# A change to a kernel

A Trainium2 kernel in raw Bass. Each change is traced through the code before it is run; then its result is given, and at the end why.

## The inputs

From the reference program:

~~~python
D_MODEL = 1024
BATCH = 1
SEQ = 512
DEPTH = 2
GRID_W = 64
CTX_LEN = 256
EPS = 1e-6
F_GROUPS = 4
F_GROUP_DIM = D_MODEL // 16
F_WIDTH = F_GROUPS * F_GROUP_DIM
M_HEADS = 4
M_HEAD_DIM = 3 * D_MODEL // 32
M_WIDTH = M_HEADS * M_HEAD_DIM
M_CHUNK = 64
K_CONV = 5
A_HEADS = 4
A_NOPE = 64
A_ROPE = 32
A_V = 3 * D_MODEL // 32
A_WIDTH = A_HEADS * A_V
Q_LORA = D_MODEL // 4
KV_LORA = D_MODEL // 8
Q_BLOCK = 128
ROPE_THETA = 10000.0
MLP_HIDDEN = 4 * D_MODEL
IN_WIDTHS = (F_WIDTH, M_WIDTH, M_WIDTH, M_WIDTH, M_WIDTH, 4 * M_HEADS, Q_LORA, KV_LORA, A_ROPE)
IN_WIDTH = F_WIDTH + 4 * M_WIDTH + 4 * M_HEADS + Q_LORA + KV_LORA + A_ROPE
MIX_WIDTH = F_WIDTH + M_WIDTH + A_WIDTH
N_META = 16
MIX_WIDTH_2 = D_MODEL
FOX_WIDTH = MIX_WIDTH_2 // 2
RET_WIDTH = MIX_WIDTH_2 - FOX_WIDTH
FOX_HEAD_DIM = 64
FOX_HEADS = FOX_WIDTH // FOX_HEAD_DIM
RET_HEADS = 4
RET_HEAD_DIM = RET_WIDTH // RET_HEADS
D_FF = -(-8 * D_MODEL // (3 * 256)) * 256
BLOCK_Q = 128
RET_CHUNK = 128
def setup_inputs(seed=0):
    out = dict(first_inputs(seed))
    for name, value in second_inputs(seed + 1).items():
        if name != "x":
            out[name + "_2"] = value
    return out
def setup_inputs(seed=0):
    import zlib
    import numpy as np
    out = dict(_drawn_inputs(seed))
    spreads = {}
    factors = {'g_norm1': 7.477,
     'g_norm2': 2.779,
     'g_mlstm': 8.0,
     'g_q_norm': 8.0,
     'g_kv_norm': 8.0,
     'ret_gn_2': 4.704,
     'ffn_norm_2': 2.848}
    for name, (base, spread) in spreads.items():
        noise = np.random.default_rng([zlib.crc32(name.encode()), seed]).standard_normal(out[name].shape)
        drawn = base * np.exp(spread * noise) if base else spread * noise
        out[name] = __import__('jax').numpy.asarray(drawn.astype(out[name].dtype))
    for name, factor in factors.items():
        out[name] = (out[name] * factor).astype(out[name].dtype)
    return out
~~~

## The kernel

This version passes the check below. Parts that the changes do not touch are left out, as marked.

~~~python
from contextlib import ExitStack, contextmanager
import numpy as np
import concourse.bass as bass
from concourse import mybir
F32 = mybir.dt.float32
F32R = mybir.dt.float32r
ALU = mybir.AluOpType
ACT = mybir.ActivationFunctionType
AX = mybir.AxisListType
P = 128
D = 1024
KT = D // P
# ... lines 13 to 77 left out
        self.sem, self.base = sem, 0
    def at(self, n):
        return self.base + n
# ... lines 81 to 109 left out
        self.ps = ctx.enter_context(nc.psum_tensor("ps", [P, 8, 512], F32))
# ... lines 111 to 252 left out
        self.arena, self.at = tensor, start
# ... lines 254 to 264 left out
class Modulation:
    def __init__(self, core, l, first, count, ring, rows, lead=0):
        self.core, self.l, self.first, self.count, self.lead = core, l, first, count, lead
# ... lines 268 to 274 left out
        core, g = self.core, self.base + i
# ... lines 276 to 298 left out
        core, g = self.core, self.base + i
# ... lines 300 to 312 left out
    def finish(self, dve):
        core, v, l = self.core, self.core.nc.vector, self.l
        step = Steps(dve, self.steps)
        b0, b1 = self.first, self.first + self.count - self.lead
        dve.wait_ge(core.mod_done, 2 * (self.base + self.count))
        b = core.param[:, P_BMOD + l * MOD_BLOCKS + b0:P_BMOD + l * MOD_BLOCKS + b1]
        mod = core.mod[:].rearrange("p s k c -> p (s k) c")[:, b0:b1, :]
        step(v.tensor_tensor(mod, core.mod_sum[:, b0 + self.lead:b1 + self.lead, :], b[:, :, None].to_broadcast([P, b1 - b0, 2]), ALU.add))
        for n, (g, scale) in enumerate(((P_G1, 1), (P_G2, 4))):
            if b0 <= scale * KT < b1:
                gn = core.param[:, g + l * KT:g + (l + 1) * KT]
                step(v.scalar_tensor_tensor(core.gain[:, n, :, :], core.mod[:, scale, :, :], 1.0,
                                            gn[:, :, None].to_broadcast([P, KT, 2]), ALU.add, ALU.mult))
        self.n = step.n
    def finish_lead(self, dve, t, inner):
        core, n = self.core, self.lead
# ... lines 329 to 341 left out
def setup(core):
# ... lines 343 to 346 left out
    with core.space("mod_ring", [P, MOD_RING * BLOCK]) as ring, core.space("silu_rows", [P, 4, D]) as rows, \
            core.space("sq", [P, 2, ALL]) as tmp:
        mod = Modulation(core, 0, 0, MOD_FIRST, ring[:], rows[:])
        with nc.Block(no_gpsimd_drain=True) as block:
# ... lines 351 to 372 left out
            def _(dve):
# ... lines 374 to 383 left out
                mod.finish(dve)
# ... lines 385 to 391 left out
        self.core, self.tokens = core, tokens
        self.squared = core.counter("tile_squared")
    def square(self, act, tmp, m, i=None, t=0, inner=0):
        core, n = self.core, self.tokens
# ... lines 396 to 399 left out
        core, n = self.core, self.tokens
# ... lines 401 to 417 left out
        self.core, self.tokens, self.gains, self.shifts, self.groups = core, tokens, gains, shifts, groups
# ... lines 419 to 423 left out
        core = self.core
# ... lines 425 to 427 left out
        core, n, groups = self.core, self.tokens, self.groups
# ... lines 429 to 442 left out
        core, n, groups, v = self.core, self.tokens, self.groups, self.core.nc.vector
# ... lines 444 to 509 left out
def out_projection(core, h, mix, tokens, gates, groups, tmp, mod=None):
# ... lines 511 to 514 left out
    with nc.Block(no_gpsimd_drain=True) as block:
# ... lines 516 to 553 left out
        def _(dve):
# ... lines 555 to 569 left out
            if mod:
                dve.wait_ge(core.free.sem, core.free.at(BUFS + OUT_BLOCKS))
                mod.finish(dve)
# ... lines 573 to 579 left out
def squared_relu_mlp(core, norm, acts, tokens, gates, groups, mods):
# ... lines 581 to 586 left out
    with ExitStack() as ctx:
# ... lines 588 to 594 left out
        with nc.Block(no_gpsimd_drain=True) as block:
# ... lines 596 to 649 left out
            def _(dve):
# ... lines 651 to 674 left out
                if mods:
                    dve.wait_ge(core.free.sem, core.free.at(BUFS + QUARTERS * per))
                    mod.finish(dve)
# ... lines 678 to 838 left out
def fourier(core, arena, acts, mix, tokens, norm, l, mod_first, mods):
# ... lines 840 to 853 left out
    with nc.Block(no_gpsimd_drain=True) as block:
# ... lines 855 to 903 left out
        def _(dve):
# ... lines 905 to 912 left out
            if mods:
                mod.all_sums(dve)
                mod.finish(dve)
# ... lines 916 to 923 left out
def latent_attention(core, arena, acts, l, mix, ctx_queries):
# ... lines 925 to 960 left out
    turned_in = core.counter("turned_probs_copied")
# ... lines 962 to 965 left out
    with nc.Block(no_gpsimd_drain=True) as block:
# ... lines 967 to 977 left out
        def _(pe):
# ... lines 979 to 1016 left out
            def scores(u):
                h, t, s0, s1 = units[u]
                if u >= 2:
                    pe.wait_ge(expd.sem, expd.at(u - 1))
                out = core.buf(u)
                for c0 in range(s0 * P, s1 * P, 512):
                    c1 = min(c0 + 512, s1 * P)
                    last = nc.tensor.matmul(out[:, c0 - s0 * P:c1 - s0 * P], qt[0:A_QK, h, t * P:(t + 1) * P],
                                            kt[0:A_QK, h, c0:c1], start=True, stop=True)
                last.then_inc(scored.sem, 1)
            def turn(u):
                h, t, s0, s1 = units[u]
                pe.wait_ge(expd.sem, expd.at(u + 1))
                if u >= 1:
                    pe.wait_ge(turned_in.sem, turned_in.at(u))
                for s in range(s1 - s0):
                    last = nc.tensor.transpose(core.ps[:, 4 + s // 4, (s % 4) * P:(s % 4 + 1) * P],
                                               probs[:, u % 3, s * P:(s + 1) * P], core.ident(P))
                last.then_inc(turned.sem, 1)
            def weigh(u):
                h, t, s0, s1 = units[u]
                pe.wait_ge(turned_in.sem, turned_in.at(u + 1))
                if u >= 2:
                    pe.wait_ge(written.sem, written.at(u - 1))
                for s in range(s0, s1):
                    last = nc.tensor.matmul(core.ps[:, 6 + u % 2, 0:A_V],
                                            probs_t[:, u % 2, (s - s0) * P:(s - s0 + 1) * P],
                                            v[:, s, h * A_V:(h + 1) * A_V], start=s == s0, stop=s == s1 - 1)
                last.then_inc(summed_v.sem, 1)
            scores(0)
            for u in range(len(units)):
                if u + 1 < len(units):
                    scores(u + 1)
                if u:
                    weigh(u - 1)
                turn(u)
            weigh(len(units) - 1)
# ... lines 1054 to 1062 left out
        def _(act):
# ... lines 1064 to 1087 left out
            def exponents(u):
                h, t, s0, s1 = units[u]
                act.wait_ge(peak.sem, peak.at(u + 1))
                if u >= 3:
                    act.wait_ge(turned.sem, turned.at(u - 2))
                nc.scalar.activation(probs[:, u % 3, 0:(s1 - s0) * P], core.buf(u)[:, 0:(s1 - s0) * P], ACT.Exp,
                                     bias=top[:, u:u + 1], accum_out=total[:, u:u + 1]).then_inc(expd.sem, 1)
            exponents(0)
            for u, (h, t, s0, s1) in enumerate(units):
# ... lines 1097 to 1099 left out
                nc.scalar.activation(probs_t[:, u % 2, 0:(s1 - s0) * P],
                                     core.ps[:, 4:6, :].rearrange("p b n -> p (b n)")[:, 0:(s1 - s0) * P],
                                     ACT.Copy).then_inc(turned_in.sem, 1)
                if u + 1 < len(units):
                    exponents(u + 1)
# ... lines 1105 to 1110 left out
        def _(dve):
# ... lines 1112 to 1153 left out
            def finish(u):
                h, t, s0, s1 = units[u]
                dve.wait_ge(summed_v.sem, summed_v.at(u + 1))
                nc.vector.tensor_scalar(y[:, t, h * A_V:(h + 1) * A_V], core.ps[:, 6 + u % 2, 0:A_V],
                                        inv[:, u:u + 1], None, ALU.mult).then_inc(written.sem, 1)
            peak_of(0)
            for u in range(len(units)):
# ... lines 1161 to 1163 left out
                if u:
                    finish(u - 1)
                dve.wait_ge(expd.sem, expd.at(u + 1))
                step(nc.vector.reciprocal(inv[:, u:u + 1], total[:, u:u + 1]))
            finish(len(units) - 1)
# ... lines 1169 to 1171 left out
    for s, k in ((tables, 48), (lora_in, 32), (rotated, 1), (squared, 3), (summed, 2), (root, 2), (normed, 2), (qk_psum, 2 * A_HEADS + TT),
                 (qk_copied, 2 * A_HEADS + TT), (scored, n), (peak, n), (expd, n), (turned, n), (turned_in, n),
# ... lines 1174 to 1191 left out
def mlstm_inputs(core, arena, acts, l, m, acc):
# ... lines 1193 to 1204 left out
    turned_in = core.counter("values_copied")
# ... lines 1206 to 1209 left out
    act_chain, exponents = core.counter("gate_act_steps"), core.counter("gate_exponents")
# ... lines 1211 to 1215 left out
    with nc.Block(no_gpsimd_drain=True) as block:
# ... lines 1217 to 1224 left out
        def _(pe):
            def turn(n):
                pe.wait_ge(core.free.sem, core.free.at(BUFS + heads2 + n + 2))
                if n:
                    pe.wait_ge(turned_in.sem, turned_in.at(n))
                for t in range(TT):
                    last = nc.tensor.transpose(out_t[:, t * P:(t + 1) * P], flat[:, n % 2, t * P:(t + 1) * P],
                                               core.ident(P))
                last.then_inc(turned.sem, 1)
            for j in range(MLSTM_BLOCKS):
# ... lines 1235 to 1237 left out
                if j > heads2 + 1:
                    turn(j - heads2 - 2)
            turn(turns - 1)
            pe.wait_ge(turned_in.sem, turned_in.at(turns))
# ... lines 1242 to 1251 left out
        def _(act):
# ... lines 1253 to 1290 left out
            act.wait_ge(exponents.sem, exponents.at(1))
# ... lines 1292 to 1294 left out
        def _(dve):
# ... lines 1296 to 1339 left out
            def gates_end():
# ... lines 1341 to 1346 left out
                v.tensor_scalar(m.top, m.peak, -1.0, None, ALU.mult).then_inc(exponents.sem, 1)
# ... lines 1348 to 1364 left out
            for n in range(turns):
# ... lines 1366 to 1373 left out
                if n >= 3:
                    c = (n - 3) * P
                    nc.vector.tensor_copy(m.out_gate[:, :, c:c + P], by_t).then_inc(turned_in.sem, 1)
# ... lines 1377 to 1383 left out
                last.then_inc(turned_in.sem, 1)
# ... lines 1385 to 1397 left out
    exponents.close(1)
# ... lines 1399 to 1402 left out
    turned_in.close(turns)
    k_turned.close(TT)
def mlstm(core, arena, scratch, m, mix, ctx_out):
# ... lines 1406 to 1415 left out
    part, both = a(1, M_HEADS * (M_DIM + 1)), a(2, M_HEADS * (M_DIM + 1))
# ... lines 1417 to 1446 left out
    with nc.Block(no_gpsimd_drain=True) as block:
# ... lines 1448 to 1465 left out
        def _(pe):
# ... lines 1467 to 1475 left out
            def weigh(u):
                d, i, t = steps_all[u]
                n = n_out(u)
                if n >= 2:
                    pe.wait_ge(w_exp.sem, w_exp.at(n - 1))
                mask = core.const[:, C_UPPER:C_UPPER + P] if d == 0 else core.const[:, C_LOWER:C_LOWER + P]
                nc.tensor.matmul(core.ps[:, n % 2, :], core.ident(P), mask[:, None, :].to_broadcast([P, M_HEADS, P]),
                                 start=True, stop=False)
                for h in range(M_HEADS):
                    last = nc.tensor.matmul(core.ps[:, n % 2, h * P:(h + 1) * P], select[0:ROWS, d * M_HEADS + h, :],
                                            tile(m.top, t), start=False, stop=h == M_HEADS - 1)
                last.then_inc(weights_p.sem, 1)
                if n >= 2:
                    pe.wait_ge(scored.sem, scored.at(n - 1))
                for h in range(M_HEADS):
                    last = nc.tensor.matmul(core.ps[:, 2 + n % 2, h * P:(h + 1) * P], tile(m.k[0:M_DIM, h, :], t),
                                            tile(m.q[0:M_DIM, h, :], t), start=True, stop=True)
                last.then_inc(scores_p.sem, 1)
# ... lines 1494 to 1522 left out
            weigh(outs[0])
            for u in range(len(steps_all)):
                n = n_out(u)
                if u in outs and n + 1 < len(outs):
                    weigh(outs[n + 1])
# ... lines 1528 to 1658 left out
FOX_SLOT, FOX_LAST = 5, 18
# ... lines 1660 to 1662 left out
SCORE_SLOTS, SUM_SLOTS = (19, 21, 24, 28), (20, 22, 25, 29)
# ... lines 1664 to 1670 left out
def hybrid_mixers(core, arena, acts, norm, l, h_hi, h_lo):
# ... lines 1672 to 1678 left out
    y_ret, score = reuse(LT + 1, RET_HEADS * RET_DIM), reuse(LT + 1, SEQ2)
    y_fox = a(LT + 1, FOX_HEADS * FOX_DIM)
    flat = a(2, SEQ2)
    norm.tmp = flat
    fv = a(LT + 1, FOX_HEADS * FOX_DIM)
    probs = a(3, 2 * (2 * P + META))
    early = Alloc(probs.rearrange("p r n -> p (r n)"))
    lf, tmp = (early(1, SEQ2)[0:FOX_HEADS, 0, :] for _ in range(2))
    c_row = a(1, SEQ2)[0:FOX_HEADS, 0, :]
    probs_t = a(2, 6 * P)
    top, total, inv = (a(1, (LT + 1) * FOX_HEADS)[:, 0, :] for _ in range(3))
    qk = a(2 * RET_HEADS, SEQ2)
    cos, sin = a(1, SEQ2)[:, 0, :], a(1, SEQ2)[:, 0, :]
    decay = a(RET_HEADS, SEQ2)
    rv, gate = a(LT + 1, 2, RET_DIM), a(LT + 1, 2, RET_DIM)
    work = a(2, SEQ2)
    sig = a(1, SEQ2)[:, 0, :]
    gain = a(1, RET_HEADS)[:, 0, :]
    mean, var = a(RET_HEADS, LT + 1), a(RET_HEADS, LT + 1)
    sq_buf = work.rearrange("p a b -> p (a b)")[:, 0:(LT + 1) * RET_DIM].rearrange("p (t n) -> p t n", t=LT + 1)
    half = RET_DIM // 2
    ret_scale, fox_scale = float(RET_DIM) ** -0.5, float(FOX_DIM) ** -0.5
    real_keys = lambda t: (t + 1) * P if t < LT else 0
    units = []
    for p in range(MIX_HEADS):
        for t in (0, 1):
            units.append(((2 * p, 2 * p + 1), t))
        for t in (2, 3):
            units += [((2 * p,), t), ((2 * p + 1,), t)]
        units.append(((2 * p, 2 * p + 1), LT))
    n_units = len(units)
    per_pair = n_units // MIX_HEADS
    rows = lambda u: TOKEN_TILES[units[u][1]][1]
    real = lambda u: real_keys(units[u][1])
    heads_of = lambda u: enumerate(units[u][0])
    size = lambda u: len(units[u][0])
    column = lambda u: sum(len(hs) for hs, _ in units[:u])
    columns = lambda ap, u: ap[0:rows(u), column(u):column(u) + size(u)]
    slot_unit = lambda j, s: 2 * (j - FOX_SLOT) + s
    is_unit = lambda u: 0 <= u < n_units
    pairs = [(LT, 0, LAT, META), (LT, LAT, META, 0)] + [(s, s * P, LAT - s * P, 0) for s in range(LT)]
    ret_part = lambda j: divmod(j - RET_FIRST, 4) if j >= RET_FIRST else (None, None)
    fox_part = lambda j: divmod(j - 1, 3) if 1 <= j < RET_FIRST else (None, None)
    is_v = lambda j: fox_part(j)[1] == 2
    is_rv, is_gate = (lambda j: ret_part(j)[1] == 2), (lambda j: ret_part(j)[1] == 3)
# ... lines 1724 to 1730 stand in the diff
    scored, peak, expd = core.counter("scores_ready"), core.counter("row_max_ready"), core.counter("probs_ready")
    turned, turned_in = core.counter("probs_turned"), core.counter("turned_probs_copied")
    summed_v, written = core.counter("attention_ready"), core.counter("attention_written")
    summed_c = core.counter("c_ready")
    block_turned, block_copied = core.counter("values_turned"), core.counter("values_copied")
    tables, rotated = core.counter("tables_in"), core.counter("ret_rotated")
    gate_in, scores_p = core.counter("ret_gate_in"), core.counter("ret_scores")
    weighted, summed = core.counter("ret_weighted"), core.counter("ret_sums")
    copied, moment, root = core.counter("ret_copied"), core.counter("ret_variance"), core.counter("ret_root")
    ready, tail = core.counter("ret_ready"), core.counter("ret_tail_cleared")
    y_turned, y_copied, hi_done = core.counter("y_turned"), core.counter("y_copied"), core.counter("y_hi_ready")
    score_ps = core.ps[:, 4:6, :].rearrange("p b n -> p (b n)")
    area = core.ps[:, 6:8, :].rearrange("p b n -> p (b n)")
    sums_at = 6 * P
    with nc.Block(no_gpsimd_drain=True) as block:
        @block.sync
        def _(sp):
            core.feed(sp, MIX_BLOCKS)
        @block.gpsimd
        def _(pool):
            pool.dma_start(cos, dram["ret_cos"]).then_inc(tables.sem, 16)
            pool.dma_start(sin, dram["ret_sin"]).then_inc(tables.sem, 16)
            pool.dma_start(decay, dram["ret_decay"]).then_inc(tables.sem, 16)
            for h in range(RET_HEADS):
                pool.dma_start(gain[:, h:h + 1], dram["ret_gn"][l, 0, h * P:(h + 1) * P][:, None]).then_inc(tables.sem, 16)
            pool.wait_ge(core.added.sem, core.added.at(0))
            pool.memset(fq[FOX_DIM:FOX_DIM + 1, :, :, :], 1.0).then_inc(ones_in.sem, 1)
            pool.wait_ge(ones_in.sem, ones_in.at(1))
            pool.memset(gate[:, LT, :, :], 0.0).then_inc(tail.sem, 1)
            pool.wait_ge(summed_c.sem, summed_c.at(1))
            for h in range(FOX_HEADS):
                p, e = divmod(h, 2)
                if p >= RING_PAIRS:
                    pool.wait_ge(expd.sem, expd.at((p - RING_PAIRS + 1) * per_pair))
                pool.dma_start(fk[FOX_DIM:FOX_DIM + 1, p % RING_PAIRS, e, :], c_row[h:h + 1, :]).then_inc(
                    (c_in if p < RING_PAIRS else c_late).sem, 16)
            pool.wait_ge(written.sem, written.at(n_units))
            pool.memset(y_ret[:, LT, :], 0.0).then_inc(tail.sem, 1)
        @block.tensor
        def _(pe):
            norm.on_pe(pe)
            free = lambda j: pe.wait_ge(core.free.sem, core.free.at(j + 1))
            def area_free(units_done, blocks_done, sums_done):
                if units_done:
                    pe.wait_ge(written.sem, written.at(units_done))
                if blocks_done:
                    pe.wait_ge(block_copied.sem, block_copied.at(blocks_done))
                if sums_done:
                    pe.wait_ge(copied.sem, copied.at(sums_done))
            def scores(u):
                c, n = TOKEN_TILES[units[u][1]]
                if u >= 1:
                    pe.wait_ge(expd.sem, expd.at(u))
                r = real(u)
                mask = core.const[:, C_LOWER:C_LOWER + P]
                for e, h in heads_of(u):
                    slot = h // 2 % RING_PAIRS
                    if h // 2 < RING_PAIRS:
                        pe.wait_ge(c_in.sem, c_in.at(16 * 2 * RING_PAIRS))
                    else:
                        pe.wait_ge(c_late.sem, c_late.at(16 * (FOX_HEADS - 2 * RING_PAIRS)))
                    out, qs = score_ps[:, e * 512:], fq[0:FOX_DIM + 1, slot, h % 2, c:c + n]
                    ks = fk[0:FOX_DIM + 1, slot, h % 2, :]
                    if r:
                        nc.tensor.matmul(out[:, 0:r], qs, ks[:, 0:r], start=True, stop=False)
                        nc.tensor.matmul(out[:, r - P:r], core.ident(P), mask, start=False, stop=True)
                    last = nc.tensor.matmul(out[0:n, r:r + META], qs, ks[:, LAT:SEQ2], start=True, stop=r > 0)
                    if not r:
                        last = nc.tensor.matmul(out[0:n, 0:META], core.ident(META), mask[0:META, 0:META], start=False,
                                                stop=True)
                last.then_inc(scored.sem, 1)
            def turn(u, blocks_done):
                n, r = rows(u), real(u)
                pe.wait_ge(expd.sem, expd.at(u + 1))
                area_free(u, blocks_done, 0)
                for e, _ in heads_of(u):
                    p0, a0 = e * (r + META), e * (r + P)
                    for s in range(r // P):
                        nc.tensor.transpose(area[:, a0 + s * P:a0 + (s + 1) * P],
                                            probs[:, u % 3, p0 + s * P:p0 + (s + 1) * P], core.ident(P))
# ... lines 1811 to 1819 stand in the diff
                    for s in range(r // P):
                        nc.tensor.matmul(out, probs_t[:, u % 2, a0 + s * P:a0 + (s + 1) * P], fv[:, s, hc],
                                         start=s == 0, stop=False)
                    last = nc.tensor.matmul(out, probs_t[0:META, u % 2, a0 + r:a0 + r + n], fv[0:META, LT, hc],
                                            start=r == 0, stop=True)
                last.then_inc(summed_v.sem, 1)
# ... lines 1826 to 1832 stand in the diff
                n = h * len(pairs) + i
                c, kr = TOKEN_TILES[s]
                if n >= 2:
                    pe.wait_ge(weighted.sem, weighted.at(n - 1))
                if i == 0:
                    pe.wait_ge(rotated.sem, rotated.at(2 * h + 2))
                    pe.wait_ge(expd.sem, expd.at(n_units))
                nc.tensor.matmul(core.ps[0:kr, 4 + n % 2, 0:nq], qk[:, 2 * h + 1, c:c + kr],
                                 qk[:, 2 * h, q0:q0 + nq], start=True, stop=True).then_inc(scores_p.sem, 1)
            def ret_sums(h, blocks_done):
                pe.wait_ge(weighted.sem, weighted.at((h + 1) * len(pairs)))
                area_free(n_units, blocks_done, h)
                for t, (c, tr) in enumerate(TOKEN_TILES):
                    keys = [LT] + (list(range(t + 1)) if t < LT else [])
                    for i, s in enumerate(keys):
                        kr = TOKEN_TILES[s][1]
                        last = nc.tensor.matmul(area[0:tr, t * P:(t + 1) * P], score[0:kr, s, c:c + tr],
                                                rv[0:kr, s, h % 2, :], start=i == 0, stop=i == len(keys) - 1)
                last.then_inc(summed.sem, 1)
            product_pair(core, pe, 0, 0, UNROLL, KT, acts, SEQ2, free, norm.wait_tile(pe))
            pe.wait_ge(ones_in.sem, ones_in.at(1))
            for j in range(2, MIX_BLOCKS):
                w = core.arrived(pe, 0, j)
                free(j)
                blocks_done = sum(b < j - 1 for b in to_turn)
# ... lines 1858 to 1876 stand in the diff
            turn_block(MIX_BLOCKS - 1, RET_HEADS)
            pe.wait_ge(core.free.sem, core.free.at(BUFS + MIX_BLOCKS))
            for b, y in enumerate((y_fox, y_ret)):
                if b:
                    pe.wait_ge(ready.sem, ready.at(RET_HEADS))
                for t, (c, tr) in enumerate(TOKEN_TILES):
                    n = b * (LT + 1) + t
                    if n >= 4:
                        pe.wait_ge(y_copied.sem, y_copied.at(n - 3))
                    for i in range(4):
                        last = nc.tensor.transpose(core.ps[:, n % 4, i * P:i * P + tr], y[0:tr, t, i * P:(i + 1) * P],
                                                   core.ident(tr))
                    last.then_inc(y_turned.sem, 1)
        @block.scalar
        def _(act):
            norm.on_act(act)
            step = Steps(act, act_chain)
            def forget_gates():
                bias = core.param[0:FOX_HEADS, P_BF + l:P_BF + l + 1]
                g = core.buf(0)[0:FOX_HEADS, :]
                step(nc.scalar.activation(like_psum(lf, SEQ2), in_psum(g, SEQ2), ACT.Identity, bias=bias))
                nc.scalar.activation(like_psum(tmp, SEQ2), in_psum(g, SEQ2), ACT.Abs, bias=bias).then_inc(core.free.sem, 1)
                act.wait_ge(core.free.sem, core.free.at(BUFS + 1))
                step(nc.scalar.activation(tmp, tmp, ACT.Exp, scale=-1.0))
                step(nc.scalar.activation(tmp, tmp, ACT.Ln, bias=core.ones[0:FOX_HEADS, 0:1]))
            def evacuate(j):
                if j in rotates:
                    return
                core.computed(act, 0, j)
                if by_dve(j - 1):
                    act.wait_ge(core.free.sem, core.free.at(BUFS + j))
                p, part = fox_part(j)
                if part in (0, 1):
                    dst = (fq, fk)[part]
                    for e in range(2):
                        last = nc.scalar.activation(like_psum(dst[0:FOX_DIM, p % RING_PAIRS, e, :], SEQ2),
                                                    in_psum(core.buf(j)[e * FOX_DIM:(e + 1) * FOX_DIM, :], SEQ2),
                                                    ACT.Copy, scale=(fox_scale, 1.0)[part])
                    last.then_inc(core.free.sem, 1)
                elif is_v(j) or is_rv(j):
                    n = to_turn.index(j)
                    if n >= 2:
                        act.wait_ge(block_turned.sem, block_turned.at(n - 1))
                    nc.scalar.activation(like_psum(flat[:, n % 2, :], SEQ2), in_psum(core.buf(j), SEQ2),
                                         ACT.Copy).then_inc(core.free.sem, 1)
# ... lines 1922 to 1927 left out
            def exponents(u):
                n, w = rows(u), real(u) + META
                act.wait_ge(peak.sem, peak.at(u + 1))
                if u >= 3:
                    act.wait_ge(turned.sem, turned.at(u - 2))
                for e, _ in heads_of(u):
                    c = column(u) + e
                    last = nc.scalar.activation(probs[0:n, u % 3, e * w:(e + 1) * w], score_ps[0:n, e * 512:e * 512 + w],
                                                ACT.Exp, bias=top[0:n, c:c + 1], accum_out=total[0:n, c:c + 1])
                last.then_inc(expd.sem, 1)
            def copy_probs(u):
                n, r = rows(u), real(u)
                act.wait_ge(turned.sem, turned.at(u + 1))
                if u >= 2:
                    act.wait_ge(summed_v.sem, summed_v.at(u - 1))
                width = size(u) * (r + P)
                by_head = lambda ap: ap[:, 0:width].rearrange("p (e n) -> p e n", e=size(u))
                dst = probs_t[:, u % 2, :]
                if r:
                    nc.scalar.activation(by_head(dst)[:, :, 0:r], by_head(area)[:, :, 0:r], ACT.Copy)
                nc.scalar.activation(by_head(dst[0:META, :])[:, :, r:r + n], by_head(area[0:META, :])[:, :, r:r + n],
                                     ACT.Copy).then_inc(turned_in.sem, 1)
            def copy_sums(h):
                act.wait_ge(summed.sem, summed.at(h + 1))
                act.wait_ge(tail.sem, tail.at(2))
                token_major_copies(lambda o, i: nc.scalar.activation(o, i, ACT.Copy), area,
                                   y_ret[:, :, h * RET_DIM:(h + 1) * RET_DIM]).then_inc(copied.sem, 1)
            def roots(h):
                act.wait_ge(moment.sem, moment.at(h + 1))
                nc.scalar.activation(var[:, h, :], var[:, h, :], ACT.Sqrt, bias=core.eps[:, 0:1],
                                     scale=1.0 / RET_DIM).then_inc(root.sem, 1)
            def copy_hi(n):
                b, t = divmod(n, LT + 1)
                c, tr = TOKEN_TILES[t]
                act.wait_ge(y_turned.sem, y_turned.at(n + 1))
                nc.scalar.activation(h_hi[:, 4 * b:4 * b + 4, c:c + tr],
                                     core.ps[:, n % 4, :].rearrange("p (i n) -> p i n", i=4)[:, :, 0:tr],
                                     ACT.Copy).then_inc(hi_done.sem, 1)
            for j in range(1, MIX_BLOCKS + 1):
                u = slot_unit(j, 0)
                if is_unit(u):
                    exponents(u)
                if j == 1:
                    core.part_hi(act, 0, j + 1)
                    core.computed(act, 0, 0)
                    forget_gates()
# ... lines 1974 to 1984 stand in the diff
                        roots(SUM_SLOTS.index(j))
            for n in range(2 * (LT + 1)):
                copy_hi(n)
                if n == 2:
                    roots(RET_HEADS - 1)
        @block.vector
        def _(dve):
            v = nc.vector
            norm.on_dve(dve, norm.tmp)
            step = Steps(dve, chain)
            bc = lambda ap: ap[:, :, None].to_broadcast([P, LT + 1, RET_DIM])
            lo, hi = slice(0, half), slice(half, RET_DIM)
            def forget_sums():
                dve.wait_ge(act_chain.sem, act_chain.at(3))
                step(v.scalar_tensor_tensor(lf, lf, 0.0, tmp, ALU.min, ALU.subtract))
                meta, reals = slice(LAT, SEQ2), slice(0, LAT)
                step(v.tensor_tensor_scan(tmp[:, meta], lf[:, meta], lf[:, meta], 0.0, ALU.add, ALU.bypass))
                step(v.tensor_tensor_scan(tmp[:, reals], lf[:, reals], lf[:, reals], tmp[:, SEQ2 - 1:SEQ2], ALU.add,
                                          ALU.bypass))
                v.tensor_scalar(c_row, tmp, -1.0, None, ALU.mult).then_inc(summed_c.sem, 1)
            def peak_of(u):
                n, w = rows(u), real(u) + META
                dve.wait_ge(scored.sem, scored.at(u + 1))
                src = score_ps[0:n, 0:w]
                if size(u) == 2:
                    src = score_ps[0:n, :].rearrange("p (e n) -> p e n", e=2)[:, :, 0:w]
                v.tensor_reduce(columns(top, u), src, AX.X, ALU.max, negate=True).then_inc(peak.sem, 1)
            def finish(u):
                n, t, c = rows(u), units[u][1], column(u)
                dve.wait_ge(summed_v.sem, summed_v.at(u + 1))
                for e, h in heads_of(u):
                    last = v.tensor_scalar(y_fox[0:n, t, h * FOX_DIM:(h + 1) * FOX_DIM],
                                           area[0:n, sums_at + e * FOX_DIM:sums_at + (e + 1) * FOX_DIM],
                                           inv[0:n, c + e:c + e + 1], None, ALU.mult)
                last.then_inc(written.sem, 1)
            def invert(u):
                dve.wait_ge(expd.sem, expd.at(u + 1))
                step(v.reciprocal(columns(inv, u), columns(total, u)))
            def rotate(j):
                n = rotates.index(j)
                core.computed(dve, 0, j)
                if n == 0:
                    dve.wait_ge(tables.sem, tables.at(16 * (3 + RET_HEADS)))
                    dve.wait_ge(core.free.sem, core.free.at(BUFS + j))
                pv = lambda r: in_psum(core.buf(j)[r, :], SEQ2)
# ... lines 2030 to 2037 left out
            def gate_flat(j):
                h, n = ret_part(j)[0], to_turn.index(j)
                dve.wait_ge(gate_in.sem, gate_in.at(h + 1))
                dve.wait_ge(core.free.sem, core.free.at(BUFS + j))
                dve.wait_ge(block_turned.sem, block_turned.at(n - 1))
                v.scalar_tensor_tensor(like_psum(flat[:, n % 2, :], SEQ2), in_psum(core.buf(j), SEQ2), gain[:, h:h + 1],
                                       like_psum(sig, SEQ2), ALU.mult, ALU.mult).then_inc(core.free.sem, 1)
            def copy_block(j):
                n = to_turn.index(j)
                dve.wait_ge(block_turned.sem, block_turned.at(n + 1))
                if is_v(j):
                    p = fox_part(j)[0]
                    dst = fv[:, :, p * P:(p + 1) * P]
                else:
                    h = ret_part(j)[0]
                    dst = (rv if is_rv(j) else gate)[:, :, h % 2, :]
                    if is_rv(j) and h >= 2:
                        dve.wait_ge(summed.sem, summed.at(h - 1))
                    if is_gate(j) and h == 0:
                        dve.wait_ge(tail.sem, tail.at(1))
                token_major_copies(v.tensor_copy, area, dst).then_inc(block_copied.sem, 1)
                dve.wait_ge(block_copied.sem, block_copied.at(n + 1))
            def weight_scores(h):
                if h:
                    dve.wait_ge(summed.sem, summed.at(h))
                for i, (s, q0, nq, c) in enumerate(pairs):
                    n, kr = h * len(pairs) + i, TOKEN_TILES[s][1]
                    dve.wait_ge(scores_p.sem, scores_p.at(n + 1))
                    v.scalar_tensor_tensor(score[0:kr, s, q0:q0 + nq], core.ps[0:kr, 4 + n % 2, 0:nq], ret_scale,
                                           decay[0:kr, h, c:c + nq], ALU.mult, ALU.mult).then_inc(weighted.sem, 1)
            def group_norm(h):
                o = y_ret[:, :, h * RET_DIM:(h + 1) * RET_DIM]
                dve.wait_ge(copied.sem, copied.at(h + 1))
                step(v.tensor_reduce(mean[:, h, :], o, AX.X, ALU.add))
                step(v.tensor_scalar(mean[:, h, :], mean[:, h, :], 1.0 / RET_DIM, None, ALU.mult))
                step(v.tensor_tensor(o, o, bc(mean[:, h, :]), ALU.subtract))
                step(v.tensor_tensor(sq_buf, o, o, ALU.mult))
                v.tensor_reduce(var[:, h, :], sq_buf, AX.X, ALU.add).then_inc(moment.sem, 1)
                step(v.tensor_tensor(o, o, gate[:, :, h % 2, :], ALU.mult))
                dve.wait_ge(root.sem, root.at(h + 1))
                step(v.reciprocal(var[:, h, :], var[:, h, :]))
                v.tensor_tensor(o, o, bc(var[:, h, :]), ALU.mult).then_inc(ready.sem, 1)
                dve.wait_ge(ready.sem, ready.at(h + 1))
            def rest(n):
                b, t = divmod(n, LT + 1)
                c, tr = TOKEN_TILES[t]
                dve.wait_ge(hi_done.sem, hi_done.at(n + 1))
                v.tensor_tensor(h_lo[:, 4 * b:4 * b + 4, c:c + tr],
                                core.ps[:, n % 4, :].rearrange("p (i n) -> p i n", i=4)[:, :, 0:tr],
# ... lines 2087 to 2097 stand in the diff
                    forget_sums()
                if j - 1 in rotates:
# ... lines 2100 to 2111 stand in the diff
                    invert(u + 1)
                if j in SUM_SLOTS:
                    group_norm(SUM_SLOTS.index(j))
            for n in range(2 * (LT + 1)):
                rest(n)
            chain.close(step.n)
    core.close(MIX_BLOCKS, MIX_BLOCKS)
    norm.close()
    n_turn, n_pairs = len(to_turn), RET_HEADS * len(pairs)
    for s in (scored, peak, expd, turned, turned_in, summed_v, written):
        s.close(n_units)
    for s, k in ((act_chain, 3), (c_in, 16 * 2 * RING_PAIRS), (c_late, 16 * (FOX_HEADS - 2 * RING_PAIRS)), (ones_in, 1), (summed_c, 1),
                 (block_turned, n_turn), (block_copied, n_turn), (tables, 16 * (3 + RET_HEADS)), (rotated, len(rotates)),
                 (gate_in, RET_HEADS), (scores_p, n_pairs), (weighted, n_pairs), (summed, RET_HEADS),
                 (copied, RET_HEADS), (moment, RET_HEADS), (root, RET_HEADS), (ready, RET_HEADS), (tail, 2),
                 (y_turned, 2 * (LT + 1)), (y_copied, 2 * (LT + 1)), (hi_done, 2 * (LT + 1))):
        s.close(k)
def load_meta(core):
    nc = core.nc
    meta = core.counter("meta_in")
    sq = Squares(core, SEQ2)
    with core.space("sq", [P, 2, ALL]) as tmp:
        with nc.Block(no_gpsimd_drain=True) as block:
            @block.sync
            def _(sp):
                sp.dma_start(core.x[:, :, LAT:SEQ2], core.dram["meta"]).then_inc(meta.sem, 16)
            @block.scalar
            def _(act):
                act.wait_ge(meta.sem, meta.at(16))
                for m in range(KT):
                    sq.square(act, tmp, m)
            @block.gpsimd
            def _(pool):
                for m in range(KT):
                    sq.add(pool, tmp, m)
    sq.close(KT)
    meta.close(16)
def store(core, result):
    stored = core.counter("result_stored")
    with core.nc.Block(no_gpsimd_drain=True) as block:
        @block.sync
        def _(sp):
            sp.dma_start(core.dram["out"], result[:, :, 0:LAT]).then_inc(stored.sem, 16)
            sp.wait_ge(stored.sem, 16)
def build(nc, dram, stop=None):
    with ExitStack() as ctx:
        core = Core(nc, ctx, dram)
# ... lines 2159 to 2382 left out
~~~

## The check

Each version is built for the chip and then run in the instruction-level simulator with its race detector on. The run must end, and the outputs must be finite and agree with the reference within bounds. A version can fail by a data race, a semaphore race, a deadlock, NaN or inf, wrong values, a read of memory that it has not written, or a refusal by the build. The simulator fills memory that was never written with NaN and refuses most reads of bytes that still belong to an earlier tile. The race detector takes semaphore waits and drains, with what follows from them, as order. Queue order serves between TensorE's matmuls and transposes, except in the row-tile case below; on another engine it does not order a compute instruction's write after an earlier compute instruction's read, whatever the distance. It also counts as data races, when nothing orders them, two engines on one PSUM bank and 32-partition quadrant, reads included; two matmuls from different row tiles of one tiling mode into one bank and quadrant; and two Pool instructions in which different Q7 cores both read or both write the same 16 partitions, the cores being counted from each operand's start partition. A wait on an engine's compute instruction covers its earlier compute instructions. Most reads of SBUF or PSUM bytes last written under another tensor's name are refused, padding included.

## Change 1, to the kernel above

~~~diff
--- before.py
+++ after.py
@@ -1724,7 +1724,8 @@
     to_turn = [j for j in range(MIX_BLOCKS) if is_v(j) or is_rv(j) or is_gate(j)]
     rotates = [j for j in range(MIX_BLOCKS) if ret_part(j)[1] in (0, 1)]
     by_dve = lambda j: j in rotates or is_gate(j)
-    weighed_by = lambda j, s: min(max(slot_unit(j, s), 0), n_units)
+    turned_by = lambda j: min(max(slot_unit(j, 1), 0), n_units)
+    weighed_by = lambda j: min(max(slot_unit(j, 1) - 1, 0), n_units)
     chain, act_chain = core.counter("mix_steps"), core.counter("mix_act_steps")
     c_in, c_late = core.counter("c_in_keys"), core.counter("c_in_late_keys")
     ones_in = core.counter("fox_ones_in")
@@ -1811,9 +1812,10 @@
                     last = nc.tensor.transpose(area[0:META, a0 + r:a0 + r + n], probs[0:n, u % 3, p0 + r:p0 + r + META],
                                                core.ident(n))
                 last.then_inc(turned.sem, 1)
-            def weigh(u):
+            def weigh(u, blocks_done):
                 n, r = rows(u), real(u)
                 pe.wait_ge(turned_in.sem, turned_in.at(u + 1))
+                area_free(0, blocks_done, 0)
                 for e, h in heads_of(u):
                     out = area[0:n, sums_at + e * FOX_DIM:sums_at + (e + 1) * FOX_DIM]
                     hc, a0 = slice(h * FOX_DIM, (h + 1) * FOX_DIM), e * (r + P)
@@ -1826,7 +1828,9 @@
             def turn_block(j, sums_done):
                 n = to_turn.index(j)
                 pe.wait_ge(core.free.sem, core.free.at(BUFS + j + 1))
-                area_free(weighed_by(j + 1, 1), n, sums_done)
+                if turned_by(j + 1):
+                    pe.wait_ge(turned_in.sem, turned_in.at(turned_by(j + 1)))
+                area_free(weighed_by(j + 1), n, sums_done)
                 turn_tokens(core, flat[:, n % 2, :], area).then_inc(block_turned.sem, 1)
             def ret_score(h, i):
                 s, q0, nq, _ = pairs[i]
@@ -1858,19 +1862,20 @@
                 for k in range(KT):
                     s = k // 4
                     u = slot_unit(j, s)
-                    if k % 4 == 0 and is_unit(u):
-                        scores(u)
+                    if k % 4 == 0:
+                        if is_unit(u - 2):
+                            weigh(u - 2, blocks_done)
+                        if is_unit(u):
+                            scores(u)
+                        if is_unit(u - 1):
+                            turn(u - 1, blocks_done)
                     last = tile_product(nc, core.buf(j), w, k, KT, acts, SEQ2)
                     if k == KT - 1:
                         last.then_inc(core.done, 1)
-                    if k % 4 == 0 and is_unit(u - 1):
-                        weigh(u - 1)
                     if k == 1 and j in SUM_SLOTS:
                         ret_sums(SUM_SLOTS.index(j), blocks_done)
                     if k == 5 and j - 1 in to_turn:
                         turn_block(j - 1, sum(b <= j for b in SUM_SLOTS))
-                    if k % 4 == 3 and is_unit(u):
-                        turn(u, blocks_done + (s == 1 and j - 1 in to_turn))
                     if k < len(pairs) and j in SCORE_SLOTS:
                         ret_score(SCORE_SLOTS.index(j), k)
             ret_sums(RET_HEADS - 1, len(to_turn) - 1)
@@ -1974,11 +1979,12 @@
                 else:
                     evacuate(j - 1)
                     core.part_hi(act, 0, j + 1)
+                if is_unit(u - 1):
+                    copy_probs(u - 1)
+                if is_unit(u + 1):
+                    exponents(u + 1)
                 if is_unit(u):
                     copy_probs(u)
-                if is_unit(u + 1):
-                    exponents(u + 1)
-                    copy_probs(u + 1)
                 if j in SUM_SLOTS:
                     copy_sums(SUM_SLOTS.index(j))
                     if j < MIX_BLOCKS:
@@ -2087,11 +2093,10 @@
                                 h_hi[:, 4 * b:4 * b + 4, c:c + tr], ALU.subtract).then_inc(y_copied.sem, 1)
             for j in range(1, MIX_BLOCKS + 1):
                 u = slot_unit(j, 0)
+                if is_unit(u - 2):
+                    finish(u - 2)
                 if is_unit(u):
                     peak_of(u)
-                if is_unit(u - 1):
-                    finish(u - 1)
-                if is_unit(u):
                     invert(u)
                 core.part_lo(dve, 0, j + 1)
                 if j == 1:
@@ -2100,12 +2105,12 @@
                     rotate(j - 1)
                 if is_gate(j - 1):
                     gate_flat(j - 1)
+                if j in SCORE_SLOTS:
+                    weight_scores(SCORE_SLOTS.index(j))
+                if is_unit(u - 1):
+                    finish(u - 1)
                 if is_unit(u + 1):
                     peak_of(u + 1)
-                if is_unit(u):
-                    finish(u)
-                if j in SCORE_SLOTS:
-                    weight_scores(SCORE_SLOTS.index(j))
                 if j - 1 in to_turn:
                     copy_block(j - 1)
                 if is_unit(u + 1):
~~~

### Trace

**Step 1. Hunks.**
- Lambdas: `weighed_by(j, s)` becomes `turned_by(j)` = slot_unit(j,1) clamped, and `weighed_by(j)` one less.
- `weigh` gains `blocks_done` and a wait on `block_copied`; it writes bank 7 (`sums_at` = 768).
- `turn_block` waits `turned_in` and one fewer `written`.
- PE loop: per half block (k=0, k=4), `weigh(u-2)`, `scores(u)`, `turn(u-1)`, all before the product.
- ACT: `copy_probs(u-1)`, `exponents(u+1)`, `copy_probs(u)`.
- DVE: `finish(u-2)` first, then `peak_of(u)` and `invert(u)`; later `weight_scores`, `finish(u-1)`, `peak_of(u+1)`.

**Step 2. Counts.** FOX_HEADS is 512/64 = 8, so there are 4 pairs (MIX_HEADS is not printed; FOX_LAST agrees). Each pair gives 2+4+1 = 7 units, so n_units = 28. `FOX_SLOT` = 5: j=5 has u=0,1 and j=18 has u=26,27, matching `FOX_LAST` = 18. Let b = 2(j-5).
- PE at j, k=0: weigh(b-2), scores(b), turn(b-1). At k=4: weigh(b-1), scores(b+1), turn(b).
- At j=19, b=28: weigh(26), turn(27), then weigh(27).
- ACT at 19 does copy_probs(27); DVE at 19 does finish(26), finish(27).

Every unit occurs once, in ascending order, on each engine, so the closes at n_units hold.

**Step 3. First trips, deadlock.**
- j=5: scores(0) meets expd 0; peak_of(0); exponents(0); k=4: scores(1) waits expd 1, then turn(0) waits expd 1. ACT skips copy_probs(-1), runs exponents(1) after peak_of(1), then copy_probs(0) after turned 1. DVE's invert(1) then waits expd 2.
- j=6, k=0: weigh(0) waits turned_in 1, met at the end of ACT trip 5. scores(2) waits expd 2, also met. turn(1) waits written 1, which is finish(0), the first action of DVE trip 6, fed by weigh(0) just issued.

Nothing in this trip waits on a later PE instruction.

**Step 4. Middle trip, j=16, b=22.** k=0: weigh(20), scores(22), turn(21) after written 21. ACT: exponents(22), evacuate(15), copy_probs(21) after turned 22. k=4: weigh(21) waits turned_in 22, met by that copy; scores(23) waits expd 23; turn(22) waits written 22 = finish(21). On DVE, finish(21) follows only peak_of(22), invert(22), part_lo and rotate/gate work. `rotate` needs `computed` of an earlier block; `gate_flat` needs `gate_in` and `block_turned` of an earlier block. ACT's exponents(23) waits peak_of(23), which follows finish(21), already fed. The chain advances.

k=5: `turn_block(15)`: turned_by(16) = 23, so copy_probs(22); that waits turned 23 (turn(22), issued at k=4) and summed_v 21 (weigh(20)). weighed_by(16) = 22, finish(21). Both are available.

**Step 5. Can weigh(u) still be pending when turn_block overwrites the area?** Yes: weigh(22) comes at j=17. It reads `probs_t`, not the area, and turn_block has waited until copy_probs(22) moved the area into `probs_t`. weigh(22) then writes bank 7 while DVE's copy_block(15) may be reading it. `area_free(0, blocks_done, 0)` at j=17 counts b < 16, including block 15, so the read is complete.

**Step 6. PSUM conflicts in banks 6 and 7.** The Trainium skill's PSUM page treats any two engines on one bank and quadrant as colliding, reads included.
- turn(u) against ACT's copy_probs(u-1): weigh(u-1), earlier on PE, waited turned_in u.
- turn(u) against finish(u-1): `written.at(u)` in `area_free(u, …)`.
- copy_probs(u) against finish(u-1): turned u+1 follows turn(u), which followed written u. A two-head t=1 unit reaches 2·384 = 768 columns, in bank 7 as well, yet stays ordered.
- copy_probs against copy_block: turn_block waits turned_in b+1; the next turn waits that block copied.
- weigh(u) against finish(u-1): turn(u) had already waited.

The dropped `+ (s == 1 and j - 1 in to_turn)` is right because both turns now precede k=5.

**Step 7. Banks 4 and 5.** `scores(u)` waits `expd.at(u)`; exponents(u-1) itself waited its peak, so both readers are complete. ret_score(0,0) waits expd 28, met by trip 18.

**Step 8. SBUF reuse.** probs[u%3]: exponents(u) waits turned u-2, meaning turn(u-3). probs_t[u%2]: copy_probs(u) waits summed_v u-1, meaning weigh(u-2). `inv` columns are distinct per unit; invert(u) precedes finish(u) by a trip for even and odd u. `fv` of pair 1 is block 6; weigh(7) is at j=9 with blocks b < 8 copied. Pair 3 is block 12; weigh(21) is at j=16. Evacuation into `fq`/`fk` keeps its place after exponents(b) and before exponents(b+1).

**Step 9. Last trip, j=19, with SCORE_SLOTS.** PE: weigh(26), turn(27), ret_score(0,0) at k=0; ret_score(0,2) waits weighted 1; weigh(27) only at k=4, after ret_score(0,3). Could DVE wait for weigh(27) before weighting? `weight_scores` now stands before `finish(u-1)`, so DVE passes finish(26), then weights scores while PE reaches k=4. weigh(27) waits copy_probs(27), fed by turn(27) at k=0. No cycle. Then finish(27) gives written 28, which ret_sums at j=20 needs.

`score` comes from `reuse`, whose base is left out; weighting starts before weigh(27), but weigh's operands `fv`, `probs_t` come from `a`, separately from `reuse` as printed. No printed line makes them overlap.

**Step 10. Block edges.** At j=4, turned_by(4) = max(-1,0) = 0, so that wait is skipped. At j=20, turned_by is 28 and weighed_by 28. The tail turn_block(MIX_BLOCKS-1) clamps likewise. weigh's `start=True` clears bits in bank 7, where transposes never accumulate and no other group is open, since `tile_product` works in `core.buf`.

**Step 11. Weighing.** No fault found. The riskiest new access is weigh's write into bank 7 after turn_block, closed by `area_free(0, blocks_done, 0)`; the likeliest cycle, at j=19, is closed by moving `weight_scores` ahead of `finish(u - 1)`. The arithmetic is unchanged. The forecast is a pass, with slight doubt over the unprinted `reuse` lines.

Verdict before the run: it passes the check (chance of passing: 90 in 100).

### Result

The version passed the check. It also gave the right result on a Trainium2 chip.

## Why change 1 passed

A near version failed with a data race:

~~~text
PsumBankConflict: PSUM bank conflict (core 0): DVE READ(ps) and the earlier PE WRITE(ps) both use PSUM bank 7, partitions 0-31, and nothing orders them: the earlier instruction is PE instruction #8903 and engine DVE is only synchronized with PE instructions through #8887.
Prior Instruction I-12139 :  PE Matmult out=[dt.float32@ps_set+3840:[[4096, 128], [1, 64]]] in=[dt.float32@arena_33_set+11488:[[28300, 128], [1, 64]], dt.float32@arena_33_set+15056:[[28300, 128], [1, 128]]] start_tensor_calc=False stop_tensor_calc=False tile_size=(128, 128) tile_position=(0, 0) 
[cut]
~~~

From that version to this one:

~~~diff
--- before.py
+++ after.py
@@ -1813,7 +1813,8 @@
                                                core.ident(n))
                 last.then_inc(turned.sem, 1)
-            def weigh(u):
+            def weigh(u, blocks_done):
                 n, r = rows(u), real(u)
                 pe.wait_ge(turned_in.sem, turned_in.at(u + 1))
+                area_free(0, blocks_done, 0)
                 for e, h in heads_of(u):
                     out = area[0:n, sums_at + e * FOX_DIM:sums_at + (e + 1) * FOX_DIM]
@@ -1864,5 +1865,5 @@
                     if k % 4 == 0:
                         if is_unit(u - 2):
-                            weigh(u - 2)
+                            weigh(u - 2, blocks_done)
                         if is_unit(u):
                             scores(u)
@@ -2105,10 +2106,10 @@
                 if is_gate(j - 1):
                     gate_flat(j - 1)
+                if j in SCORE_SLOTS:
+                    weight_scores(SCORE_SLOTS.index(j))
                 if is_unit(u - 1):
                     finish(u - 1)
                 if is_unit(u + 1):
                     peak_of(u + 1)
-                if j in SCORE_SLOTS:
-                    weight_scores(SCORE_SLOTS.index(j))
                 if j - 1 in to_turn:
                     copy_block(j - 1)
~~~

The place most easily broken is bank 7, now that `weigh` runs up to a block later than the scores it belongs to. At k == 5, `turn_block(j - 1)` fills `area`; five token tiles of 128 columns reach column 640, so they cross from bank 6 into bank 7. DVE's `copy_block(j - 1)` reads them there. At k == 0 of the next block PE issues `weigh(u - 2)`, which writes bank 7 from `sums_at = 6 * P`. Its `turned_in` wait follows ACT only and says nothing of DVE's copy. The added `area_free(0, blocks_done, 0)` waits on `block_copied` for every block with `b < j - 1`, which includes the one just turned.

The near version lacked that line and its argument. Its message gives a PE write at 3840 = 6·512 + 768, 64 wide, which is `weigh`'s output for e = 0, conflicting with a DVE read of bank 7 that nothing orders. The DVE instruction is cut; `copy_block` is the likely reader. The deciding rule comes from the message and the Trainium skill's PSUM page: two engines on one bank and quadrant must be ordered, whatever the columns. The simulator and the chip run both passed for this version; the near version has no chip run shown.

The trace in hindsight. The forecast was right. Step 5 decided it: it took the right kind of pair, with block 15 at j=17 as its case, and closed it with the line the near version lacked.

Step 4 is false in "finish(21) follows only peak_of(22), invert(22), part_lo": on DVE at j=16, `finish(20)` comes before `peak_of(22)`. It is fed by weigh(20) at k=0, so the conclusion stands. The other counts of units, trips and semaphore values recount correctly.

Step 10's "transposes never accumulate" was a guess here: the PSUM page says it of 1- or 2-byte elements, and `ps` is F32. Step 9 rested on the left-out base of `reuse`; the passing runs show no fault there.

To carry over. When matmuls are moved to a later slot of a software pipeline, check every other engine that reads their PSUM bank at the new time, different columns included, and find the semaphore wait that orders that read before the write.
